# A change to a kernel

A Trainium2 kernel in Tile for eight cores. Each change is traced through the code before it is run; then its result is given, and at the end why.

## The inputs

From the reference program:

~~~python
D_MODEL = 1024
BATCH = 1
SEQ = 1024
DEPTH = 2
N_A_LAYERS = DEPTH // 2
N_B_LAYERS = DEPTH - N_A_LAYERS
HEAD_DIM = 64
MIX_WIDTH = D_MODEL
MEM_HEADS = 4
MEM_WIDTH = MEM_HEADS * HEAD_DIM
N_MEM = 256
LRU_WIDTH = MIX_WIDTH - MEM_WIDTH
LRU_BLOCKS = 6
LRU_BLOCK = LRU_WIDTH // LRU_BLOCKS
CONV_WIDTH = 4
LRU_C = 8.0
SWA_Q_HEADS = (MIX_WIDTH - MEM_WIDTH) // HEAD_DIM
SWA_KV_HEADS = 4
SWA_GROUP = SWA_Q_HEADS // SWA_KV_HEADS
KV_WIDTH = SWA_KV_HEADS * HEAD_DIM
WINDOW = 128
BLOCK = 128
ROPE_DIM = HEAD_DIM // 4
ROPE_THETA = 500000.0
D_FF = -(-8 * D_MODEL // (3 * 256)) * 256
A_IN_WIDTH = 2 * LRU_WIDTH + MEM_WIDTH
B_IN_WIDTH = SWA_Q_HEADS * HEAD_DIM + MEM_WIDTH
EPS = 1e-6
NEG_INF = -1e30
kernel_name = "hybrid_rglru_swa_sink_yoco"
_drawn_inputs = setup_float32
def setup_float32(seed: int = 0) -> dict:
    key = jax.random.key(0)
    ks = jax.random.split(key, 24)
    def nrm(k, shape, scale):
        return jax.random.normal(k, shape, dtype=jnp.float32) * scale
    def gain(k, shape):
        return 1.0 + 0.05 * jax.random.normal(k, shape, dtype=jnp.float32)
    u = jax.random.uniform(ks[14], (N_A_LAYERS, LRU_WIDTH), dtype=jnp.float32,
                           minval=0.81, maxval=0.998)
    a0 = jnp.sqrt(u)
    lru_lambda = jnp.log(a0) - jnp.log1p(-a0)
    return {
        "x": nrm(ks[0], (BATCH, SEQ, D_MODEL), 1.0),
        "mem": nrm(ks[1], (BATCH, N_MEM, D_MODEL), 1.0),
        "norm_mix_pre": gain(ks[2], (DEPTH, D_MODEL)),
        "norm_mix_post": gain(ks[3], (DEPTH, D_MODEL)),
        "norm_ffn_pre": gain(ks[4], (DEPTH, D_MODEL)),
        "norm_ffn_post": gain(ks[5], (DEPTH, D_MODEL)),
        "mem_norm": gain(ks[6], (D_MODEL,)),
        "w_mem_kv": nrm(ks[7], (DEPTH, D_MODEL, 2 * MEM_WIDTH), D_MODEL ** -0.5),
        "w_in_a": nrm(ks[8], (N_A_LAYERS, D_MODEL, A_IN_WIDTH), D_MODEL ** -0.5),
        "conv_w": nrm(ks[9], (N_A_LAYERS, CONV_WIDTH, LRU_WIDTH), CONV_WIDTH ** -0.5),
        "conv_b": nrm(ks[10], (N_A_LAYERS, LRU_WIDTH), 0.02),
        "w_gate_r": nrm(ks[11], (N_A_LAYERS, LRU_BLOCKS, LRU_BLOCK, LRU_BLOCK), LRU_BLOCK ** -0.5),
        "b_gate_r": nrm(ks[12], (N_A_LAYERS, LRU_WIDTH), 0.02),
        "w_gate_i": nrm(ks[13], (N_A_LAYERS, LRU_BLOCKS, LRU_BLOCK, LRU_BLOCK), LRU_BLOCK ** -0.5),
        "b_gate_i": nrm(ks[15], (N_A_LAYERS, LRU_WIDTH), 0.02),
        "lru_lambda": lru_lambda,
        "norm_kv": gain(ks[16], (D_MODEL,)),
        "w_kv_shared": nrm(ks[17], (D_MODEL, 2 * KV_WIDTH), D_MODEL ** -0.5),
        "w_in_b": nrm(ks[18], (N_B_LAYERS, D_MODEL, B_IN_WIDTH), D_MODEL ** -0.5),
        "sinks": nrm(ks[19], (N_B_LAYERS, SWA_Q_HEADS), 1.0),
        "w_out": nrm(ks[20], (DEPTH, MIX_WIDTH, D_MODEL), MIX_WIDTH ** -0.5),
        "w_ffn_in": nrm(ks[21], (DEPTH, D_MODEL, 2 * D_FF), D_MODEL ** -0.5),
        "w_ffn_out": nrm(ks[22], (DEPTH, D_FF, D_MODEL), D_FF ** -0.5),
    }
def setup_float32(seed=0):
    import zlib
    import numpy as np
    out = dict(_drawn_inputs(seed))
    spreads = {}
    factors = {'mem_norm': 2.816, 'b_gate_r': 8.0, 'b_gate_i': 7.689, 'sinks': 18.023, 'norm_kv': 7.444}
    for name, (base, spread) in spreads.items():
        noise = np.random.default_rng([zlib.crc32(name.encode()), seed]).standard_normal(out[name].shape)
        drawn = base * np.exp(spread * noise) if base else spread * noise
        out[name] = __import__('jax').numpy.asarray(drawn.astype(out[name].dtype))
    for name, factor in factors.items():
        out[name] = (out[name] * factor).astype(out[name].dtype)
    return out
def setup_inputs():
    return {k: jnp.asarray(v).astype(jnp.bfloat16) for k, v in setup_float32(0).items()}
~~~

## The kernel

This version passes the check below.

~~~python
from contextlib import ExitStack
import numpy as np
import ml_dtypes
from concourse import bass, mybir
from concourse.libnrt import PhysicalAddress
from concourse.replica_groups import get_dma_mask_from_physical, logical_to_physical_core_id
BF = mybir.dt.bfloat16
F32 = mybir.dt.float32
ALU = mybir.AluOpType
ACTF = mybir.ActivationFunctionType
AX = mybir.AxisListType
POOL = mybir.EngineType.Pool
G8 = [list(range(8))]
EPS = 1e-6
D = 1024
FF = 2816
FH = FF // 2
GROUPS = [(0, 4), (4, 4), (8, 3)]
def input_shard_spec():
    return {}
def _consts():
    bf = ml_dtypes.bfloat16
    ident = np.eye(128, dtype=np.float32).astype(bf)
    per = np.zeros((8, 128, 80), np.float32)
    for r in range(8):
        p, h = r // 2, r % 2
        for b in range(3):
            for s in range(8):
                on = 1.0 if (s % 2 == h and s < 2 * p) else 0.0
                i = b * 8 + s
                if s == 0:
                    per[r, :, i] = 0.0
                    per[r, :, 24 + i] = 0.0
                else:
                    per[r, :, i] = on
                    per[r, :, 24 + i] = 1.0 - on
                per[r, :, 48 + i] = on
        per[r, :, 72] = 0.5 if p == 0 else 0.0
        per[r, :, 73] = 1.0 if p > 0 else 0.0
        per[r, :, 74] = 1.0 - h
        per[r, :, 75] = float(h)
    q = np.arange(128)[:, None]
    c = np.arange(256)[None, :]
    rel = q + 128 - c
    ok = (rel >= 0) & (rel < 128)
    mask = np.zeros((8, 128, 256), np.float32)
    for r in range(8):
        o = ok & ((r > 0) | (c >= 128))
        mask[r] = np.where(o, 0.0, -1e30)
    inv = 1.0 / (500000.0 ** (np.arange(0, 16, 2, dtype=np.float32) / np.float32(16)))
    ang = np.arange(1024, dtype=np.float32)[:, None] * inv[None, :].astype(np.float32)
    cs, sn = np.cos(ang), np.sin(ang)
    rope = np.concatenate([cs, cs, sn, sn], axis=1).astype(np.float32)
    return ident, per, mask.astype(bf), rope
def kernel(tc, ins, outs):
    nc = tc.nc
    ident_np, per_np, mask_np, rope_np = _consts()
    c_ident = nc.inline_tensor(ident_np, name="c_ident")
    c_per = nc.inline_tensor(per_np, name="c_per")
    c_mask = nc.inline_tensor(mask_np, name="c_mask")
    c_rope = nc.inline_tensor(rope_np, name="c_rope")
    pid = nc.sync.partition_id()
    hh = pid % 2
    pp = pid // 2
    es = ExitStack()
    const = es.enter_context(tc.sbuf_pool(name="const", bufs=1))
    wts = es.enter_context(tc.sbuf_pool(name="wts", bufs=1))
    ffw = es.enter_context(tc.sbuf_pool(name="ffw", bufs=1))
    act = es.enter_context(tc.sbuf_pool(name="act", bufs=1))
    rcv = es.enter_context(tc.sbuf_pool(name="rcv", bufs=1))
    psA = es.enter_context(tc.psum_pool(name="psA", bufs=8))
    def bankA(name="bA"):
        return psA.tile([128, 512], F32, name=name, tag="bA")
    def bankAh(name="bAh"):
        return psA.tile([128, 1024], BF, name=name, tag="bA")
    def mm(out, l, r, start, stop, **k):
        return nc.tensor.matmul(out, lhsT=l, rhs=r, start=start, stop=stop, **k)
    SYNC = mybir.DependencyInfo(mybir.DependencyClass.Sync, mybir.DependencyReason.DATA)
    def behind(i, j):
        tc.add_manual_dep(i.ins, j.ins.name, SYNC, reason="pace loads")
    recent = []
    def ld(out, in_, pace=0, after=None):
        i = nc.sync.dma_start(out=out, in_=in_)
        if pace and len(recent) >= pace:
            behind(i, recent[-pace])
        if after is not None:
            behind(i, after)
        recent.append(i)
        return i
    carry_g = rcv.tile([128, 8, 6], F32, name="carry_g")
    rmix = rcv.tile([128, 2, D], BF, name="rmix")
    rhn = [rcv.tile([128, 8, 128], BF, name=f"rhn{l}") for l in range(2)]
    rff = [rcv.tile([128, D], BF, name=f"rff{l}") for l in range(2)]
    rkv = rcv.tile([128, 768], BF, name="rkv")
    rout = rcv.tile([128, 8, D], BF, name="rout")
    rdum = rcv.tile([128, 24], BF, name="rdum")
    mes = ExitStack()
    ma = mes.enter_context(tc.sbuf_pool(name="mixa", bufs=1))
    warm = const.tile([128, 1], F32, name="warm")
    nc.vector.memset(warm[:], 0.0)
    nc.scalar.preload_act_table_set("natural_log_exp_and_others")
    wz = const.tile([128, 512], BF, name="wz")
    nc.vector.memset(wz[:], 0.0)
    x2 = ma.tile([128, 2, D], BF, name="x2", tag="x2")
    xh = act.tile([128, D], BF, name="xh", tag="ho")
    xs = ins["x"][0]
    for t in range(2):
        ld(x2[:, t, :], xs[bass.ds(pp * 256 + t * 128, 128), :])
    ld(xh[0:3, :], xs[bass.ds((pp * 256 + 1021) % 1024, 3), :])
    sc = nc.scalar.dma_start
    ident = const.tile([128, 128], BF, name="ident")
    sc(out=ident[:], in_=c_ident[:, :])
    vA = const.tile([16, 128], BF, name="vA")
    vB = const.tile([56, 128], BF, name="vB")
    vC = const.tile([24, 128], BF, name="vC")
    sc(out=vA[:], in_=ins["norm_mix_pre"].rearrange("l (k p) -> (l k) p", p=128))
    sc(out=vB[0:24, :], in_=ins["conv_w"][0].rearrange("j (b p) -> (j b) p", p=128))
    gq = nc.gpsimd.dma_start
    for i, n in enumerate(["conv_b", "b_gate_r", "b_gate_i", "lru_lambda"]):
        gq(out=vB[24 + 6 * i:30 + 6 * i, :], in_=ins[n][0].rearrange("(b p) -> b p", p=128))
    gq(out=vB[48:56, :], in_=ins["mem_norm"].rearrange("(k p) -> k p", p=128))
    gq(out=vC[0:16, :], in_=ins["norm_ffn_pre"].rearrange("l (k p) -> (l k) p", p=128))
    gq(out=vC[16:24, :], in_=ins["norm_kv"].rearrange("(k p) -> k p", p=128))
    wA = wts.tile([128, 8, 1024], BF, name="wA0", tag="wA")
    wina = ins["w_in_a"][0].rearrange("(k p) c -> p k c", p=128)
    for kh in range(2):
        ld(wA[:, kh * 4:kh * 4 + 4, 0:384], wina[:, kh * 4:kh * 4 + 4, bass.ds(hh * 384, 384)])
    per = const.tile([128, 80], F32, name="per")
    ld(per[:], c_per[bass.ds(pid, 1), :, :].rearrange("o p c -> p (o c)"))
    wg = wts.tile([128, 2, 3, 128], BF, name="wg")
    ld(wg[:, 0], ins["w_gate_r"][0][bass.ds(hh * 3, 3)].rearrange("b i j -> i b j"))
    ld(wg[:, 1], ins["w_gate_i"][0][bass.ds(hh * 3, 3)].rearrange("b i j -> i b j"))
    mem = [act.tile([128, D], BF, name=f"mem{t}", tag="xn", bufs=2) for t in range(2)]
    for t in range(2):
        ld(mem[t][:], ins["mem"][0][t * 128:(t + 1) * 128, :])
    ld(wA[:, :, 384:768], wina[:, :, bass.ds(768 + hh * 384, 384)])
    wmkv = ins["w_mem_kv"]
    wmk0 = wts.tile([128, 8, 2, 128], BF, name="wmk0")
    ld(wmk0[:, :, 0, :], wmkv[0].rearrange("(k p) c -> p k c", p=128)[:, :, bass.ds(hh * 128, 128)])
    ld(wA[:, :, 768:896], wina[:, :, bass.ds(1536 + hh * 128, 128)])
    ld(wmk0[:, :, 1, :], wmkv[0].rearrange("(k p) c -> p k c", p=128)[:, :, bass.ds(256 + hh * 128, 128)])
    wO = wts.tile([128, 8, D], BF, name="wO0", tag="wO")
    ld(wO[:, 0:3, :], ins["w_out"][0][bass.ds(hh * 384, 384), :].rearrange("(k p) c -> p k c", p=128))
    ld(wO[:, 3, :], ins["w_out"][0][bass.ds(768 + hh * 128, 128), :])
    xo = act.tile([128, D], BF, name="xo")
    ld(xo[:], xs[bass.ds(pid * 128, 128), :])
    wM = wts.tile([128, 8, 512], BF, name="wM0", tag="wM")
    ld(wM[:], wmkv[1].rearrange("(k p) c -> p k c", p=128))
    gpost = [None] * 4
    def load_gpost(i, after=None):
        g = const.tile([128, D], BF, name=f"gpost{i}", tag="gpost", bufs=2)
        ld(g[:], ins["norm_mix_post" if i % 2 == 0 else "norm_ffn_post"][i // 2:i // 2 + 1, :].broadcast_to([128, D]),
           pace=2, after=after)
        gpost[i] = g
    def load_win(l, after={}):
        win = ffw.tile([128, 8, 2, FH], BF, name=f"win{l}", tag="win")
        src = ins["w_ffn_in"][l].rearrange("(k p) c -> p k c", p=128)
        i = 0
        for (t0, n) in GROUPS:
            for g in range(2):
                for kh in range(4):
                    ld(win[:, kh * 2:kh * 2 + 2, g, t0 * 128:(t0 + n) * 128],
                       src[:, kh * 2:kh * 2 + 2, bass.ds(g * FF + hh * FH + t0 * 128, n * 128)], pace=3,
                       after=after.get(i))
                    i += 1
        return win
    def load_wout(l, after=None):
        wout = ffw.tile([128, 11, D], BF, name=f"wou{l}", tag="wou")
        srco = ins["w_ffn_out"][l][bass.ds(hh * FH, FH), :].rearrange("(k p) c -> p k c", p=128)
        for a in range(0, 11, 2):
            b = min(a + 2, 11)
            ld(wout[:, a:b, :], srco[:, a:b, :], pace=2, after=after)
        return wout
    identf = const.tile([128, 128], F32, name="identf")
    onesf = const.tile([128, 128], F32, name="onesf")
    nc.gpsimd.memset(onesf[:], 1.0)
    mhalf = const.tile([128, 1], F32, name="mhalf")
    nc.gpsimd.memset(mhalf[:], -0.5)
    nc.gpsimd.tensor_copy(identf[:], ident[:])
    zz = const.tile([128, 256], F32, name="zz")
    nc.gpsimd.memset(zz[:], 0.0)
    diag = const.tile([128, 12, 128], BF, name="diag")
    def columns(v, n, name):
        ps = bankAh()
        nc.tensor.transpose(ps[:, 0:n], v[:], ident[0:n, 0:n])
        o = const.tile([128, n], F32, name=name)
        nc.vector.tensor_copy(o[:], ps[:, 0:n])
        return o
    uid = [0]
    last_junk = [None]
    def sq_sum(src, n=128):
        uid[0] += 1
        ss = act.tile([128, 4], F32, name=f"ss{uid[0]}", tag="ss", bufs=4)
        junk = act.tile([128, D], BF, name=f"jk{uid[0]}", tag="jk", bufs=1)
        o = 0
        for i, s in enumerate(src):
            w = s.shape[-1]
            nc.scalar.activation(junk[0:n, o:o + w], s, ACTF.Square, accum_out=ss[0:n, i:i + 1])
            o += w
        last_junk[0] = junk
        return ss
    def rstd_of(src, n=128):
        ss = sq_sum(src, n)
        r = act.tile([128, 1], F32, name=f"rs{uid[0]}", tag="rs", bufs=8)
        c = ss[0:n, 0:1]
        if len(src) == 3:
            nc.gpsimd.tensor_scalar(c, c, ss[0:n, 1:2], None, op0=ALU.add)
        if len(src) == 1:
            nc.gpsimd.tensor_scalar(c, c, float(D * EPS), None, op0=ALU.add)
        else:
            m = len(src) - 1
            nc.gpsimd.tensor_scalar(c, c, ss[0:n, m:m + 1], float(D * EPS), op0=ALU.add, op1=ALU.add)
        nc.gpsimd.tensor_tensor(r[0:n], ss[0:n, 0:1], mhalf[0:n], op=ALU.pow)
        return r
    def transposed(xn, n=128):
        o = []
        for a, b in ((0, 5), (5, 8)):
            ps = bankAh()
            for k in range(a, b):
                nc.tensor.transpose(ps[:, (k - a) * n:(k - a + 1) * n], xn[0:n, k * 128:(k + 1) * 128], ident[0:n, 0:n])
            o.append(ps[:, 0:(b - a) * n].rearrange("p (k t) -> p k t", k=b - a))
        return o
    def gain_evac(out, ps, g):
        nc.vector.tensor_tensor(out, ps, g.unsqueeze(2).broadcast_to(list(ps.shape)), op=ALU.mult)
    def gain_evac2(out, ps, g, both=False):
        gain_evac(out[:, 0:5, :], ps[0], g[:, 0:5])
        if both:
            gain_evac(out[:, 5:8, :], ps[1], g[:, 5:8])
            return
        for k in range(5, 8):
            nc.scalar.activation(out[:, k, :], ps[1][:, k - 5, :], ACTF.Copy, scale=g[:, k:k + 1])
    def keep_warm(src, n):
        ps = bankA()
        for i in range(n):
            mm(ps[:, 0:src.shape[-1]], wz[:, 0:128], src, True, True)
    HALF = [slice(0, 512), slice(512, 1024)]
    PART = [slice(0, 640), slice(640, 1024)]
    TRI = [slice(0, 512), slice(512, 768), slice(768, 1024)]
    def post(l, halves, base, outs_, parts=HALF):
        r = rstd_of([halves(i) for i in range(len(parts))])
        gm = act.tile([128, D], F32, name=f"gm{l}", tag="pt", bufs=1)
        for i, s in enumerate(parts):
            nc.vector.scalar_tensor_tensor(gm[:, s], halves(i), 32.0, gpost[l][:, s], op0=ALU.mult, op1=ALU.mult)
        def write(o, which=(0, 1)):
            for s in [PART[i] for i in which]:
                nc.vector.scalar_tensor_tensor(o[:, s], gm[:, s], r[:], base[:, s], op0=ALU.mult, op1=ALU.add)
        for o in outs_:
            write(o)
        return write
    def normed2(h):
        r = rstd_of([h[:, s] for s in PART])
        keep_warm(last_junk[0][:, 512:1024], 6)
        uid[0] += 1
        r32 = act.tile([128, 1], F32, name=f"rr{uid[0]}", tag="rs", bufs=8)
        xn = act.tile([128, D], BF, name=f"xn{uid[0]}", tag="xn", bufs=2)
        nc.vector.tensor_scalar(xn[:, 0:640], h[:, 0:640], r[:], 32.0, op0=ALU.mult, op1=ALU.mult)
        nc.gpsimd.tensor_scalar(r32[:], r[:], 32.0, None, op0=ALU.mult)
        nc.scalar.activation(xn[:, 640:1024], h[:, 640:1024], ACTF.Copy, scale=r32[:])
        return xn
    with tc.collective(
        replica_groups=G8,
        shared_outs=[carry_g[:], rmix[:], rhn[0][:], rhn[1][:], rff[0][:], rff[1][:], rkv[:], rout[:], rdum[:]],
        sems=8,
    ) as cc:
        S_CAR, S_MIX, S_HN0, S_HN1, S_FF0, S_FF1, S_KV, S_OUT = cc.sems
        def share_engines(base, target, node, want):
            ph = [logical_to_physical_core_id(base + r, node, trn_type="TRN2") for r in range(8)]
            masks = [get_dma_mask_from_physical(ph[r], ph[target]) for r in range(8)]
            load = [0] * 16
            res = {}
            for r in sorted(range(8), key=lambda r: (bin(masks[r]).count("1"), r)):
                es_ = sorted((e for e in range(16) if masks[r] >> e & 1), key=lambda e: (load[e], e))[:want]
                for e in es_:
                    load[e] += 1
                res[r] = es_
            return res
        def p2p(sem, fn, n=256, eng=16, gather=False):
            for arm in tc.SwitchCoreId([POOL], n=n):
                lg = arm.logical
                rank = lg % 8
                ps = arm.pa.phys
                used = 0
                todo = fn(rank)
                transfers = []
                for (target, src, dst, *want_) in todo:
                    pd = logical_to_physical_core_id(lg - rank + target, arm.node_id_4 & 1, trn_type="TRN2")
                    free = get_dma_mask_from_physical(ps, pd) & ~used
                    want = want_[0] if want_ else eng // len(todo)
                    es_ = [e for e in range(16) if free >> e & 1][:want]
                    if gather:
                        es_ = share_engines(lg - rank, target, arm.node_id_4 & 1, want)[rank]
                    m = sum(1 << e for e in es_)
                    used |= m
                    pa = PhysicalAddress.from_phys(pd)
                    transfers.append(bass.RemoteDMATransfer(
                        dma_engine_mask=m, srcs=[src],
                        dsts=[bass.Dst(dst, rid=pa.rid, pnc=pa.pnc, write_sem=sem.sem)],
                        alu_op=bass.HOSTGEN_ALU_COPY))
                if transfers:
                    cc.remote_dma_fused(transfers)
        def mem_scores(pool, q_of, k_of, nm_):
            ps = [bankA() for b in range(2)]
            for c in range(2):
                for b in range(2):
                    mm(ps[b][:, c * 256:(c + 1) * 256], q_of(b, c), k_of(b, c), True, True)
            return ps
        def mem_soft(pool, ps, nm_, pr):
            nm = pool.tile([128, 4], F32, name=nm_ + "nm")
            for b in range(2):
                nc.vector.tensor_reduce(nm[:, 2 * b:2 * b + 2], ps[b][:].rearrange("p (u m) -> p u m", u=2), axis=AX.X,
                                        op=ALU.max, negate=True)
            sm = pool.tile([128, 4], F32, name=nm_ + "sm")
            for u in range(4):
                nc.scalar.activation(pr[:, u, :], ps[u // 2][:, (u % 2) * 256:(u % 2 + 1) * 256], ACTF.Exp,
                                     bias=nm[:, u:u + 1], accum_out=sm[:, u:u + 1])
            return pr, sm
        def mem_scale(pr, sm):
            nc.vector.reciprocal(sm[:], sm[:])
            for u in range(4):
                nc.vector.tensor_scalar(pr[:, u, :], pr[:, u, :], sm[:, u:u + 1], None, op0=ALU.mult)
        def mem_out(pr, pT, v_of, out_of):
            pt = bankAh()
            for u in range(4):
                for m in range(2):
                    i = u * 2 + m
                    nc.tensor.transpose(pt[:, i * 128:(i + 1) * 128], pr[:, u, m * 128:(m + 1) * 128], ident[:])
            nc.vector.tensor_copy(pT.rearrange("p a b -> p (a b)"), pt[:])
            po = bankA()
            for c in range(2):
                for b in range(2):
                    for m in range(2):
                        mm(po[b * 64:(b + 1) * 64, c * 128:(c + 1) * 128], v_of(b, c, m), pT[:, (b * 2 + c) * 2 + m, :],
                           m == 0, m == 1)
            nc.scalar.copy(out_of, po[:, 0:256])
        def rows_diag(rs, widths, name):
            out = []
            for i, (r, w) in enumerate(zip(rs, widths)):
                dg = ma.tile([128, 128], F32, name=f"{name}d{i}", tag="dg", bufs=3)
                nc.vector.tensor_scalar(dg[0:w, 0:w], identf[0:w, 0:w], r[0:w], 32.0, op0=ALU.mult, op1=ALU.mult)
                out.append(dg)
            return out
        def rows(dgs, widths):
            ps = bankA()
            o = 0
            for dg, w in zip(dgs, widths):
                mm(ps[:, o:o + w], onesf[0:w, :], dg[0:w, 0:w], True, True)
                o += w
            return ps
        man = tc.manual_schedule(engines={mybir.EngineType.PE, mybir.EngineType.DVE, mybir.EngineType.Activation, POOL})
        man.__enter__()
        pack = ffw.tile([128, 11, D], BF, name="pack", tag="wou")[:].rearrange("p a b -> p (a b)")
        hn = pack[:, 0:2080].rearrange("p (k t) -> p k t", k=8)
        xr = ma.tile([128, 3, 260], BF, name="xr")
        xc = ma.tile([128, 3, 256], BF, name="xc")
        memT = pack[:, 2080:4128].rearrange("p (k t) -> p k t", k=8)
        R0 = ma.tile([128, 260], F32, name="R0")
        keep_warm(wz[:], 9)
        rx = [None] * 3
        xt = []
        ssh = act.tile([128, 1], F32, name="ssh")
        jh = act.tile([128, D], F32, name="jh", tag="f")
        rx[0] = act.tile([128, 1], F32, name="rsh")
        nc.vector.scalar_tensor_tensor(jh[0:3, :], xh[0:3, :], 1.0, xh[0:3, :], op0=ALU.mult, op1=ALU.mult, accum_out=ssh[0:3, :])
        for t in range(2):
            rx[1 + t] = rstd_of([x2[:, t, :]])
            xt.append(transposed(x2[:, t, :]))
            if t == 0:
                vecA = columns(vA, 16, "vecA")
                g_mix = [vecA[:, 0:8], vecA[:, 8:16]]
                gain_evac2(hn[:, :, 3:131], xt[0], g_mix[0], both=True)
        nc.gpsimd.tensor_scalar(ssh[0:3, :], ssh[0:3, :], float(D * EPS), None, op0=ALU.add)
        nc.gpsimd.tensor_tensor(rx[0][0:3], ssh[0:3, :], mhalf[0:3], op=ALU.pow)
        hps = bankAh()
        for k in range(8):
            nc.tensor.transpose(hps[:, k * 4:k * 4 + 3], xh[0:3, k * 128:(k + 1) * 128], ident[0:3, 0:3])
        gain_evac2(hn[:, :, 131:259], xt[1], g_mix[0])
        gain_evac(hn[:, :, 0:3], hps[:, 0:32].rearrange("p (k t) -> p k t", k=8)[:, :, 0:3], g_mix[0])
        keep_warm(wz[:], 4)
        vec = columns(vB, 56, "vecB")
        g_mem = vec[:, 48:56]
        v8 = vec[:, 0:48].rearrange("p (g b) -> p g b", g=8)
        sel = const.tile([128, 8, 3], F32, name="sel")
        nc.vector.tensor_scalar(sel[:], v8[:, :, 0:3], per[:, 74:75], None, op0=ALU.mult)
        nc.vector.scalar_tensor_tensor(sel[:], v8[:, :, 3:6], per[:, 75:76], sel[:], op0=ALU.mult, op1=ALU.add)
        cb, b_r, b_i, lam = (sel[:, 4 + i, :] for i in range(4))
        xr_ps = []
        def proj_xr(b):
            ps = bankA()
            for k in range(8):
                mm(ps[:, 0:259], wA[:, k, b * 128:(b + 1) * 128], hn[:, k, 0:259], k == 0, k == 7)
            xr_ps.append(ps)
        def scale_xr(b):
            nc.vector.tensor_tensor(xr[:, b, 0:259], xr_ps[b][:, 0:259], R0[:, 0:259], op=ALU.mult)
        dgx = rows_diag(rx, (3, 128, 128), "R0")
        for b in range(3):
            for j in range(4):
                i = j * 3 + b
                e = nc.gpsimd if (b, j) in ((1, 2), (1, 3), (2, 0), (2, 1), (2, 2), (2, 3)) else nc.vector
                e.tensor_scalar(diag[:, i, :], ident[:], sel[:, j, b:b + 1], None, op0=ALU.mult)
        rm = [None] * 2
        mt = [None] * 2
        proj_xr(0)
        psR = rows(dgx, (3, 128, 128))
        proj_xr(1)
        rm[0] = rstd_of([mem[0][:]])
        l1 = const.tile([128, 3], F32, name="l1")
        nc.scalar.activation(l1[:], lam, ACTF.Abs)
        nc.scalar.activation(l1[:], l1[:], ACTF.Exp, scale=-1.0)
        nc.scalar.activation(l1[:], l1[:], ACTF.Ln, bias=1.0)
        nc.scalar.activation(R0[:, 0:3], psR[:, 0:3], ACTF.Copy, scale=per[:, 73:74])
        nc.scalar.copy(R0[:, 3:259], psR[:, 3:259])
        rm[1] = rstd_of([mem[1][:]])
        nc.gpsimd.memset(rout[:], 0.0)
        nc.scalar.activation(warm[:], warm[:], ACTF.Tanh)
        ls4 = const.tile([128, 3], F32, name="ls4")
        hb = const.tile([128, 6], F32, name="hb")
        nc.vector.tensor_scalar(hb[:].rearrange("p (g b) -> p g b", g=2), sel[:, 5:7, :], 0.5, None, op0=ALU.mult)
        def f32tile(tag, name, **k):
            return act.tile([128, D], F32, name=name, tag=tag, **k)[:, 0:768].rearrange("p (b t) -> p b t", b=3)
        tr = ma.tile([128, 3, 256], BF, name="tr")
        ti = ma.tile([128, 3, 256], BF, name="ti")
        av = f32tile("h", "av", bufs=2)
        uu = f32tile("h", "uu", bufs=2)
        mu = f32tile("pt", "mu")
        hl = f32tile("f", "hl")
        srs = ma.tile([128, 3], F32, name="srs")
        csend = ma.tile([128, 6], F32, name="csend")
        def conv(b):
            ps2 = bankA()
            for j in range(4):
                mm(ps2[:, 0:256], diag[:, j * 3 + b, :], xr[:, b, j:j + 256], j == 0, j == 3)
            nc.vector.tensor_scalar(xc[:, b, :], ps2[:, 0:256], cb[:, b:b + 1], None, op0=ALU.add)
        def gates(b):
            ps = bankA()
            for gi in range(2):
                mm(ps[:, gi * 256:gi * 256 + 256], wg[:, gi, b, :], xc[:, b, :], True, True)
            nc.scalar.activation(tr[:, b, :], ps[:, 0:256], ACTF.Tanh, bias=hb[:, b:b + 1], scale=0.5,
                                 accum_out=srs[:, b:b + 1])
            nc.scalar.activation(av[:, b, :], tr[:, b, :], ACTF.Exp, bias=ls4[:, b:b + 1], scale=ls4[:, b:b + 1])
            nc.scalar.activation(ti[:, b, :], ps[:, 256:512], ACTF.Tanh, bias=hb[:, 3 + b:4 + b], scale=0.5)
        def gate_fin(b):
            m = mu[:, b, :]
            nc.vector.scalar_tensor_tensor(m, av[:, b, :], -1.0, av[:, b, :], op0=ALU.mult, op1=ALU.mult)
            nc.vector.tensor_scalar(m, m, -1.0, 1.0, op0=ALU.max, op1=ALU.add)
            nc.vector.scalar_tensor_tensor(uu[:, b, :], ti[:, b, :], 1.0, xc[:, b, :], op0=ALU.add, op1=ALU.mult)
        nc.vector.tensor_scalar(ls4[:], lam, 0.0, None, op0=ALU.min)
        nc.vector.tensor_tensor(ls4[:], ls4[:], l1[:], op=ALU.subtract)
        nc.vector.tensor_scalar(ls4[:], ls4[:], 4.0, None, op0=ALU.mult)
        gps = []
        gts = []
        gg = ma.tile([128, 3, 256], BF, name="gg")
        yT = ma.tile([128, 4, 256], BF, name="yT")
        def gate_proj(b):
            ps = bankA()
            for k in range(8):
                mm(ps[:, 0:256], wA[:, k, 384 + b * 128:512 + b * 128], hn[:, k, 3:259], k == 0, k == 7)
            gps.append(ps)
        def gate_in(b):
            gt = ma.tile([128, 256], F32, name="gt", tag="gt", bufs=3)
            nc.vector.tensor_tensor(gt[:], gps[b][:, 0:256], R0[:, 3:259], op=ALU.mult)
            gts.append(gt)
        def mem_up(t):
            gain_evac(memT[:, 0:5, t * 128:(t + 1) * 128], mt[t][0], g_mem[:, 0:5])
            gain_evac(memT[:, 5:8, t * 128:(t + 1) * 128], mt[t][1], g_mem[:, 5:8])
        scale_xr(0)
        conv(0)
        scale_xr(1)
        proj_xr(2)
        gates(0)
        conv(1)
        scale_xr(2)
        gate_proj(0)
        gates(1)
        conv(2)
        gate_proj(1)
        gates(2)
        gate_proj(2)
        mt[0] = transposed(mem[0][:])
        psq = bankA()
        for k in range(8):
            mm(psq[:, 0:256], wA[:, k, 768:896], hn[:, k, 3:259], k == 0, k == 7)
        mt[1] = transposed(mem[1][:])
        keep_warm(wz[:], 7)
        gate_fin(0)
        gate_fin(1)
        dgm = rows_diag(rm, (128, 128), "Rm")
        sg = ma.tile([128, 3], F32, name="sg")
        nc.vector.scalar_tensor_tensor(sg[:], srs[:], 256.0, ls4[:], op0=ALU.add, op1=ALU.mult)
        nc.scalar.activation(csend[:, 0:3], sg[:], ACTF.Exp)
        gate_fin(2)
        for b in range(3):
            nc.scalar.activation(mu[:, b, :], mu[:, b, :], ACTF.Sqrt, scale=0.25)
        for b in range(3):
            gate_in(b)
        def mult_u(b, e):
            nc.vector.tensor_tensor(mu[:, b, 0:1], mu[:, b, 0:1], per[:, 72:73], op=ALU.max)
            e.tensor_tensor(uu[:, b, :], uu[:, b, :], mu[:, b, :], op=ALU.mult)
        def scan0(b):
            nc.vector.tensor_tensor_scan(hl[:, b, :], av[:, b, :], uu[:, b, :], 0.0, op0=ALU.mult, op1=ALU.add)
        mult_u(0, nc.vector)
        mult_u(1, nc.gpsimd)
        scan0(0)
        mult_u(2, nc.vector)
        scan0(1)
        scan0(2)
        cl = nc.vector.tensor_copy(csend[:, 3:6].unsqueeze(2), hl[:, :, 255:256])
        inc = cc.remote_dma_broadcast_einops(carry_g[:], csend[:], remote_sem=S_CAR, repeat="R p f -> S p R f")
        for b in range(3):
            nc.scalar.activation(gg[:, b, :], gts[b][:], ACTF.Gelu_apprx_tanh)
        nc.scalar.preload_act_table_set("exp_and_others")
        mem_up(0)
        mem_up(1)
        psRm = rows(dgm, (128, 128))
        Rm = act.tile([128, 260], F32, name="Rm")
        nc.vector.tensor_copy(Rm[:, 0:256], psRm[:, 0:256])
        mkT0 = ma.tile([128, 256], F32, name="mkT0")
        mv0 = ma.tile([128, 2, 128], BF, name="mv0")
        mqT = ma.tile([128, 256], F32, name="mqT")
        nc.vector.scalar_tensor_tensor(mqT[:], psq[:, 0:256], 0.125, R0[:, 3:259], op0=ALU.mult, op1=ALU.mult)
        psk = bankA()
        for k in range(8):
            mm(psk[:, 0:256], wmk0[:, k, 0, :], memT[:, k, :], k == 0, k == 7)
        nc.vector.tensor_tensor(mkT0[:], psk[:, 0:256], Rm[:, 0:256], op=ALU.mult)
        psc = mem_scores(ma, lambda b, c: mqT[b * 64:(b + 1) * 64, c * 128:(c + 1) * 128],
                         lambda b, c: mkT0[b * 64:(b + 1) * 64, :], "m0")
        psv0 = bankA()
        for t in range(2):
            for k in range(8):
                mm(psv0[:, t * 128:t * 128 + 128], memT[:, k, t * 128:(t + 1) * 128], wmk0[:, k, 1, :],
                   k == 0, k == 7)
        keep_warm(wz[:], 6)
        pr, sm = mem_soft(ma, psc, "m0", pack[:, 4128:5152].rearrange("p (u m) -> p u m", u=4))
        for t in range(2):
            nc.vector.tensor_scalar(mv0[:, t, :], psv0[:, t * 128:t * 128 + 128], rm[t][:], 32.0,
                                    op0=ALU.mult, op1=ALU.mult)
        cc.wait_inc(S_CAR, inc, acquire=[carry_g[:]])
        ca = ma.tile([128, 3, 8], F32, name="ca")
        cbt = ma.tile([128, 3, 8], F32, name="cbt")
        v3 = lambda o: per[:, o:o + 24].rearrange("p (b s) -> p b s", b=3)
        nc.vector.tensor_tensor(ca[:], carry_g[:, :, 0:3].rearrange("p s b -> p b s"), v3(0), op=ALU.mult)
        nc.vector.tensor_tensor(cbt[:], carry_g[:, :, 3:6].rearrange("p s b -> p b s"), v3(48), op=ALU.mult)
        nc.vector.tensor_tensor(ca[:], ca[:], v3(24), op=ALU.add)
        cs = ma.tile([128, 3, 8], F32, name="cs")
        nc.vector.tensor_tensor_scan(cs[:].rearrange("p b s -> p (b s)"), ca[:].rearrange("p b s -> p (b s)"),
                                     cbt[:].rearrange("p b s -> p (b s)"), 0.0, op0=ALU.mult, op1=ALU.add)
        def scan1(b, e):
            nc.vector.tensor_tensor_scan(hl[:, b, :], av[:, b, :], uu[:, b, :], cs[:, b, 7:8], op0=ALU.mult, op1=ALU.add)
            e.tensor_tensor(yT[:, b, :], hl[:, b, :], gg[:, b, :], op=ALU.mult)
        scan1(0, nc.gpsimd)
        nc.vector.reciprocal(sm[:], sm[:])
        for u in range(4):
            nc.scalar.activation(pr[:, u, :], pr[:, u, :], ACTF.Copy, scale=sm[:, u:u + 1])
        scan1(1, nc.gpsimd)
        scan1(2, nc.vector)
        keep_warm(wz[:], 3)
        mem_out(pr, pack[:, 5152:6176].rearrange("p (u m) -> p u m", u=8), lambda b, c, m: mv0[:, m, b * 64:(b + 1) * 64], yT[:, 3, :])
        part = ma.tile([128, 2, D], BF, name="part", tag="x2")
        cps = []
        psw = [[bankA() for n in range(2)] for t in range(2)]
        for t in range(2):
            for n in range(2):
                for k in range(4):
                    mm(psw[t][n][:], yT[:, k, t * 128:(t + 1) * 128], wO[:, k, n * 512:(n + 1) * 512], k == 0, k == 3)
                cps.append((nc.vector.tensor_copy if n == 0 else nc.scalar.copy)(part[:, t, HALF[n]], psw[t][n][:]))
        p2p(S_MIX, lambda r: [(r - r % 2 + t, part[:, t, :], rmix[:, r % 2, :]) for t in range(2)], n=128)
        load_gpost(0, after=cl)
        win0 = load_win(0, after={12: cps[-2]})
        mkT1 = act.tile([128, 2, 256], BF, name="mkT1")
        mv1 = act.tile([128, 2, 256], BF, name="mv1")
        psk = bankA()
        for j in range(2):
            for k in range(8):
                mm(psk[:, j * 256:(j + 1) * 256], wM[:, k, j * 128:(j + 1) * 128], memT[:, k, :], k == 0, k == 7)
        psv = bankA()
        for t in range(2):
            for k in range(8):
                mm(psv[:, t * 256:(t + 1) * 256], memT[:, k, t * 128:(t + 1) * 128], wM[:, k, 256:512],
                   k == 0, k == 7)
        vec = columns(vC, 24, "vecC")
        g_ffn = [vec[:, 0:8], vec[:, 8:16]]
        g_kv = vec[:, 16:24]
        r32m = act.tile([128, 2], F32, name="r32m")
        for t in range(2):
            nc.gpsimd.tensor_scalar(r32m[:, t:t + 1], rm[t][:], 32.0, None, op0=ALU.mult)
        Rm_, psk_, psv_ = Rm, psk, psv
        def mem1_up():
            nc.vector.tensor_tensor(mkT1[:], psk_[:].rearrange("p (j t) -> p j t", j=2),
                                    Rm_[:, 0:256].unsqueeze(1).broadcast_to([128, 2, 256]), op=ALU.mult)
            for t in range(2):
                nc.scalar.activation(mv1[:, t, :], psv_[:, t * 256:(t + 1) * 256], ACTF.Copy, scale=r32m[:, t:t + 1])
        cc.wait_inc(S_MIX, 16, acquire=[rmix[:]])
        mes.close()
        keep_warm(wz[:], 14)
        mixed = act.tile([128, D], F32, name="mixed", tag="f")
        for s in PART:
            nc.vector.tensor_tensor(mixed[:, s], rmix[:, 0, s], rmix[:, 1, s], op=ALU.add)
        h1 = act.tile([128, D], F32, name="h1", tag="h", bufs=2)
        post(0, lambda i: mixed[:, PART[i]], xo, [h1], parts=PART)
        def ffn(l, h_in, win, S_HN, S_FF, fp, later):
            xn = normed2(h_in)
            hT = fp.tile([128, 8, 128], BF, name=f"hT{l}")
            gain_evac2(hT, transposed(xn), g_ffn[l])
            p2p(S_HN, lambda r: [(r ^ 1, hT[:], rhn[l][:])], n=128)
            if l == 0:
                mem1_up()
            mids = []
            wout = None
            for who, src in enumerate((hT, rhn[l])):
                if who == 1:
                    cc.wait_inc(S_HN, 16, acquire=[rhn[l][:]])
                mid = fp.tile([128, 11, 128], BF, name=f"mid{l}{who}")
                for (t0, n) in GROUPS:
                    pg = bankA()
                    pu = bankA()
                    for i in range(n):
                        f = (t0 + i) * 128
                        for g, ps in enumerate((pg, pu)):
                            for k in range(8):
                                m_ = mm(ps[:, i * 128:(i + 1) * 128], win[:, k, g, f:f + 128], src[:, k, :],
                                        k == 0, k == 7)
                                if wout is None:
                                    wout = later(m_)
                    sl = fp.tile([128, 512], BF, name="sl", tag="sl", bufs=2)
                    nc.scalar.activation(sl[:, 0:n * 128], pg[:, 0:n * 128], ACTF.Silu)
                    nc.vector.tensor_tensor(mid[:, t0:t0 + n, :].rearrange("p a b -> p (a b)"), sl[:, 0:n * 128],
                                            pu[:, 0:n * 128], op=ALU.mult)
                mids.append(mid)
            if l == 0:
                nc.scalar.preload_act_table(ACTF.Exp)
            fpart = fp.tile([128, D], BF, name=f"fp{l}")
            def outp(mid, evac):
                for c in TRI:
                    w = c.stop - c.start
                    ps = bankA()
                    for k in range(11):
                        mm(ps[:, 0:w], mid[:, k, :], wout[:, k, c], k == 0, k == 10)
                    evac(c, ps[:, 0:w])
            outp(mids[1], lambda c, ps: nc.scalar.copy(fpart[:, c], ps))
            p2p(S_FF, lambda r: [(r ^ 1, fpart[:], rff[l][:])], n=128)
            cc.wait_inc(S_FF, 16, acquire=[rff[l][:]])
            f = act.tile([128, D], F32, name=f"f{l}", tag="f")
            outp(mids[0], lambda c, ps: nc.vector.tensor_tensor(f[:, c], ps, rff[l][:, c], op=ALU.add))
            if l == 0:
                keep_warm(wz[:], 8)
            return f
        L1 = {}
        def later0(m_):
            w = load_wout(0, after=m_)
            load_gpost(1)
            wkv = wts.tile([128, 8, 512], BF, name="wkv", tag="wM")
            ld(wkv[:], ins["w_kv_shared"].rearrange("(k p) c -> p k c", p=128), pace=2)
            wB = wts.tile([128, 8, 1024], BF, name="wB", tag="wA")
            for i in range(4):
                ld(wB[:, 2 * i:2 * i + 2], ins["w_in_b"][0].rearrange("(k p) c -> p k c", p=128)[:, 2 * i:2 * i + 2], pace=2)
            wO1 = wts.tile([128, 8, D], BF, name="wO1", tag="wO")
            for i in range(4):
                ld(wO1[:, 2 * i:2 * i + 2, :],
                   ins["w_out"][1][256 * i:256 * i + 256, :].rearrange("(g d) c -> d g c", d=128), pace=2)
            rope = const.tile([128, 32], F32, name="rope")
            ld(rope[:], c_rope[bass.ds(pid * 128, 128), :], pace=2)
            msk = const.tile([128, 256], BF, name="msk")
            ld(msk[:], c_mask[bass.ds(pid, 1), :, :].rearrange("o p c -> p (o c)"), pace=2)
            snk = const.tile([128, 12], BF, name="snk")
            ld(snk[:], ins["sinks"][0:1, :].broadcast_to([128, 12]), pace=2)
            L1.update(wkv=wkv, wB=wB, wO1=wO1, rope=rope, msk=msk, snk=snk)
            return w
        with tc.sbuf_pool(name="ff0", bufs=1, reuse_waits="tile") as fp:
            f0 = ffn(0, h1, win0, S_HN0, S_FF0, fp, later0)
            load_gpost(2)
            win1 = load_win(1)
        wkv, wB, wO1, rope, msk, snk = (L1[k] for k in ("wkv", "wB", "wO1", "rope", "msk", "snk"))
        h2 = act.tile([128, D], F32, name="h2", tag="h", bufs=2)
        h2b = act.tile([128, D], BF, name="h2b", tag="xn", bufs=2)
        write_h = post(1, lambda i: f0[:, TRI[i]], h1, [h2b], parts=TRI)
        with tc.sbuf_pool(name="mixb", bufs=1, reuse_waits="tile") as mb:
            snf = mb.tile([128, 12], F32, name="snf")
            nsk = mb.tile([128, 12], F32, name="nsk")
            nc.gpsimd.tensor_copy(snf[:], snk[:])
            nc.gpsimd.tensor_scalar(nsk[:], snf[:], -1.0, None, op0=ALU.mult)
            r2 = rstd_of([h2b[:, s] for s in PART])
            xt = transposed(h2b[:])
            hk = mb.tile([128, 8, 128], BF, name="hk")
            hq = mb.tile([128, 8, 128], BF, name="hq")
            gain_evac2(hk, xt, g_kv)
            gain_evac2(hq, xt, g_mix[1])
            rk = mb.tile([128, 2], F32, name="rk")
            rops = mb.tile([128, 2, 32], F32, name="rops")
            for i, f in enumerate((32.0, 4.0)):
                nc.gpsimd.tensor_scalar(rk[:, i:i + 1], r2[:], f, None, op0=ALU.mult)
                nc.gpsimd.tensor_scalar(rops[:, i, :], rope[:], r2[:], f, op0=ALU.mult, op1=ALU.mult)
            def do_rope(ps, H, i, dst):
                A = mb.tile([128, 8, 16], F32, name="rA", tag="rA", bufs=2)
                B = mb.tile([128, 8, 16], F32, name="rB", tag="rB", bufs=2)
                A, B = A[:, 0:H], B[:, 0:H]
                nc.vector.tensor_tensor(A, ps[:, :, 0:16], rops[:, i, 0:16].unsqueeze(1).broadcast_to([128, H, 16]), op=ALU.mult)
                nc.vector.tensor_tensor(B, ps[:, :, 0:16], rops[:, i, 16:32].unsqueeze(1).broadcast_to([128, H, 16]), op=ALU.mult)
                nc.vector.tensor_tensor(dst[:, :, 0:8], A[..., 0:8], B[..., 8:16], op=ALU.subtract)
                nc.vector.tensor_tensor(dst[:, :, 8:16], A[..., 8:16], B[..., 0:8], op=ALU.add)
            heads = lambda ap: ap.rearrange("p (h d) -> p h d", d=64)
            def proj(src, w, c0, n):
                ps = bankA()
                for k in range(8):
                    mm(ps[:, 0:n], src[:, k, :], w[:, k, c0:c0 + n], k == 0, k == 7)
                return ps
            kvx = mb.tile([128, 768], BF, name="kvx")
            ksb = mb.tile([128, 256], BF, name="ksb")
            qsb = mb.tile([128, 1024], BF, name="qsb")
            qT = mb.tile([128, 8, 128], BF, name="qT")
            oT = mb.tile([128, 8, 128], BF, name="oT")
            def q_up(j0, j1, eng):
                ps = bankAh()
                for j in range(j0, j1):
                    nc.tensor.transpose(ps[:, (j - j0) * 128:(j - j0 + 1) * 128], qsb[:, j * 128:(j + 1) * 128], ident[:])
                eng(qT[:, j0:j1, :].rearrange("p a b -> p (a b)"), ps[:, 0:(j1 - j0) * 128])
            def q_in(ps, c0):
                nc.vector.tensor_scalar(qsb[:, c0:c0 + 256], ps[:, 0:256], rk[:, 1:2], None, op0=ALU.mult)
                do_rope(heads(ps[:, 0:256]), 4, 1, heads(qsb[:, c0:c0 + 256]))
            psk = proj(hk, wkv, 0, 256)
            write_h(h2, (0,))
            nc.vector.tensor_scalar(ksb[:], psk[:, 0:256], rk[:, 0:1], None, op0=ALU.mult)
            do_rope(heads(psk[:, 0:256]), 4, 0, heads(ksb[:]))
            psv = proj(hk, wkv, 256, 256)
            nc.scalar.activation(kvx[:, 512:768], psv[:, 0:256], ACTF.Copy, scale=rk[:, 0:1])
            write_h(h2, (1,))
            psq0 = proj(hq, wB, 0, 256)
            kt = bankAh()
            for n in range(4):
                for d in range(2):
                    nc.tensor.transpose(kt[d * 64:(d + 1) * 64, n * 128:(n + 1) * 128], ksb[:, n * 64:(n + 1) * 64], ident[:])
            nc.vector.tensor_copy(kvx[:, 0:512], kt[:, 0:512])
            p2p(S_KV, lambda r: [((r + 1) % 8, kvx[:], rkv[:])], n=256, eng=8)
            q_in(psq0, 0)
            psq1 = proj(hq, wB, 256, 256)
            q_in(psq1, 256)
            psm_ = proj(hq, wB, 768, 256)
            nc.scalar.activation(qsb[:, 768:1024], psm_[:, 0:256], ACTF.Copy, scale=rk[:, 1:2])
            psq2 = proj(hq, wB, 512, 256)
            q_up(6, 8, nc.scalar.copy)
            psc = mem_scores(mb, lambda b, c: qT[b * 64:(b + 1) * 64, 6 + c, :],
                             lambda b, c: mkT1[b * 64:(b + 1) * 64, c, :], "m1")
            q_up(0, 4, nc.vector.tensor_copy)
            prb = ffw.tile([128, 11, D], BF, name="pack1", tag="wou")[:].rearrange("p a b -> p (a b)")[:, 0:4096].rearrange(
                "p (h m) -> p h m", h=16)
            nmx = mb.tile([128, 16], F32, name="nmx")
            sme = mb.tile([128, 16], F32, name="sme")
            es_ = mb.tile([128, 16], F32, name="es")
            rsm = mb.tile([128, 16], F32, name="rsm")
            osb = mb.tile([128, 1024], BF, name="osb")
            sps = {3: psc}
            def scores_own(i):
                ps = [bankA() for b in range(2)]
                sps[i] = ps
                for b in range(2):
                    mm(ps[b][:], ident[:], msk[:].unsqueeze(1).broadcast_to([128, 2, 256]), True, False, skip_group_check=True)
                scores_half(i, kvx, 128, False)
            def scores_half(i, kk, off, last):
                for c in range(2):
                    for b in range(2):
                        h = 4 * i + 2 * c + b
                        kv = h // 3
                        o = c * 256 + off
                        mm(sps[i][b][:, o:o + 128], qT[b * 64:(b + 1) * 64, h // 2, :],
                           kk[b * 64:(b + 1) * 64, kv * 128:(kv + 1) * 128], False, last and c == 1, skip_group_check=True)
            def soft_max(i):
                for b in range(2):
                    cs_ = slice(4 * i + b, 4 * i + b + 3, 2)
                    nc.vector.tensor_reduce(nmx[:, cs_], sps[i][b][:].rearrange("p (h m) -> p h m", h=2), axis=AX.X,
                                            op=ALU.max, negate=True)
                if i < 3:
                    cs_ = slice(4 * i, 4 * i + 4)
                    nc.vector.tensor_tensor(nmx[:, cs_], nmx[:, cs_], nsk[:, cs_], op=ALU.min)
                    nc.gpsimd.tensor_tensor(es_[:, cs_], snf[:, cs_], nmx[:, cs_], op=ALU.add)
            def soft_exp(i):
                for b in range(2):
                    for c in range(2):
                        h = 4 * i + 2 * c + b
                        nc.scalar.activation(prb[:, h, :], sps[i][b][:, c * 256:(c + 1) * 256], ACTF.Exp,
                                             bias=nmx[:, h:h + 1], accum_out=sme[:, h:h + 1])
                if i < 3:
                    nc.scalar.activation(es_[:, 4 * i:4 * i + 4], es_[:, 4 * i:4 * i + 4], ACTF.Exp)
            def pv(i, eng):
                pt = bankAh()
                for u in range(4):
                    for m in range(2):
                        j = u * 2 + m
                        nc.tensor.transpose(pt[:, j * 128:(j + 1) * 128], prb[:, 4 * i + u, m * 128:(m + 1) * 128], ident[:])
                pT = mb.tile([128, 8, 128], BF, name="pT", tag="pT", bufs=2)
                eng(pT[:].rearrange("p a b -> p (a b)"), pt[:])
                cs_ = slice(4 * i, 4 * i + 4)
                if i < 3:
                    nc.gpsimd.tensor_tensor(sme[:, cs_], sme[:, cs_], es_[:, cs_], op=ALU.add)
                nc.vector.reciprocal(rsm[:, cs_], sme[:, cs_])
                po = bankA()
                for u in range(4):
                    kv = (4 * i + u) // 3
                    for m in range(2):
                        if i == 3:
                            v = mv1[:, m, u * 64:(u + 1) * 64]
                        else:
                            v = (rkv, kvx)[m][:, 512 + kv * 64:512 + (kv + 1) * 64]
                        mm(po[:, u * 64:(u + 1) * 64], pT[:, u * 2 + m, :], v, m == 0, m == 1)
                nc.vector.tensor_tensor(heads(osb[:, i * 256:(i + 1) * 256]), heads(po[:, 0:256]),
                                        rsm[:, cs_].unsqueeze(2).broadcast_to([128, 4, 64]), op=ALU.mult)
            def o_up(i, eng):
                ps = bankAh()
                for j in range(2):
                    nc.tensor.transpose(ps[:, j * 128:(j + 1) * 128], osb[:, (2 * i + j) * 128:(2 * i + j + 1) * 128], ident[:])
                eng(oT[:, 2 * i:2 * i + 2, :].rearrange("p a b -> p (a b)"), ps[:, 0:256])
            soft_max(3)
            scores_own(0)
            soft_exp(3)
            q_in(psq2, 512)
            cc.wait_inc(S_KV, 8, acquire=[rkv[:]])
            scores_half(0, rkv, 0, True)
            soft_max(0)
            soft_exp(0)
            q_up(4, 6, nc.vector.tensor_copy)
            scores_own(1)
            scores_half(1, rkv, 0, True)
            soft_max(1)
            soft_exp(1)
            pv(3, nc.vector.tensor_copy)
            scores_own(2)
            scores_half(2, rkv, 0, True)
            keep_warm(wz[:], 3)
            soft_max(2)
            soft_exp(2)
            pv(0, nc.vector.tensor_copy)
            o_up(3, nc.vector.tensor_copy)
            keep_warm(wz[:], 3)
            pv(1, nc.vector.tensor_copy)
            o_up(0, nc.vector.tensor_copy)
            keep_warm(wz[:], 3)
            pv(2, nc.vector.tensor_copy)
            o_up(1, nc.scalar.copy)
            psm = [bankA() for n in range(2)]
            def w_out(j, n, first, last):
                mm(psm[n][:], oT[:, j, :], wO1[:, j, n * 512:(n + 1) * 512], first, last)
            for j in (6, 7, 0, 1, 2, 3):
                for n in range(2):
                    w_out(j, n, j == 6, False)
            o_up(2, nc.vector.tensor_copy)
            for n in range(2):
                for j in (4, 5):
                    w_out(j, n, False, j == 5)
            keep_warm(wz[:], 8)
            h3 = act.tile([128, D], F32, name="h3", tag="h", bufs=2)
            post(2, lambda i: psm[i][:], h2, [h3])
        def later1(m_):
            w = load_wout(1, after=m_)
            load_gpost(3)
            return w
        with tc.sbuf_pool(name="ff1", bufs=1, reuse_waits="tile") as fp:
            for step in range(2):
                p2p(S_OUT, lambda r: [(r, wz[:, 0:8], rdum[:, 8 * step:8 * step + 8], 16)] if r else [], n=256)
            f1 = ffn(1, h3, win1, S_HN1, S_FF1, fp, later1)
        ho = act.tile([128, D], BF, name="ho", tag="ho")
        post(3, lambda i: f1[:, TRI[i]], h3, [ho], parts=TRI)
        man.__exit__(None, None, None)
        p2p(S_OUT, lambda r: [(0, ho[:], rout[:, r, :], 4)], n=256, gather=True)
        cc.wait_inc(S_OUT, 32, acquire=[rout[:]])
    for i in range(4):
        (nc.sync if i % 2 == 0 else nc.scalar).dma_start(
            out=outs[0][0, i * 256:(i + 1) * 256, :].rearrange("(r p) f -> p r f", p=128), in_=rout[:, 2 * i:2 * i + 2, :])
    es.close()
~~~

## The check

Each version is built for the chip and then run in the instruction-level simulator with its race detector on. The run must end, and the outputs must be finite and agree with the reference within bounds. A version can fail by a data race, a semaphore race, a deadlock, NaN or inf, wrong values, a read of memory that it has not written, or a refusal by the build. The simulator fills memory that was never written with NaN and refuses most reads of bytes that still belong to an earlier tile. Tile gives a tile its slot at its first write; tiles of one tag take their slots in the order in which the code first writes them, while other ready work may be reordered; a deadlock over slots is found when the kernel is built.

## Change 1, to the kernel above

~~~diff
--- before.py
+++ after.py
@@ -93,7 +93,7 @@
     rff = [rcv.tile([128, D], BF, name=f"rff{l}") for l in range(2)]
     rkv = rcv.tile([128, 768], BF, name="rkv")
     rout = rcv.tile([128, 8, D], BF, name="rout")
-    rdum = rcv.tile([128, 24], BF, name="rdum")
+    rdum = rcv.tile([128, 8], BF, name="rdum")
     mes = ExitStack()
     ma = mes.enter_context(tc.sbuf_pool(name="mixa", bufs=1))
     warm = const.tile([128, 1], F32, name="warm")
@@ -269,7 +269,9 @@
             load = [0] * 16
             res = {}
             for r in sorted(range(8), key=lambda r: (bin(masks[r]).count("1"), r)):
-                es_ = sorted((e for e in range(16) if masks[r] >> e & 1), key=lambda e: (load[e], e))[:want]
+                al = [e for e in range(16) if masks[r] >> e & 1]
+                st = len(al) // want
+                es_ = [al[(r + i * st) % len(al)] for i in range(want)]
                 for e in es_:
                     load[e] += 1
                 res[r] = es_
@@ -851,14 +853,14 @@
             load_gpost(3)
             return w
         with tc.sbuf_pool(name="ff1", bufs=1, reuse_waits="tile") as fp:
-            for step in range(2):
-                p2p(S_OUT, lambda r: [(r, wz[:, 0:8], rdum[:, 8 * step:8 * step + 8], 16)] if r else [], n=256)
+            for step in range(4):
+                p2p(S_OUT, lambda r: [(r, wz[:, 0:8], rdum[:], 16)] if r else [], n=256)
             f1 = ffn(1, h3, win1, S_HN1, S_FF1, fp, later1)
         ho = act.tile([128, D], BF, name="ho", tag="ho")
         post(3, lambda i: f1[:, TRI[i]], h3, [ho], parts=TRI)
         man.__exit__(None, None, None)
-        p2p(S_OUT, lambda r: [(0, ho[:], rout[:, r, :], 4)], n=256, gather=True)
-        cc.wait_inc(S_OUT, 32, acquire=[rout[:]])
+        p2p(S_OUT, lambda r: [(0, ho[:], rout[:, r, :], 8)], n=256, gather=True)
+        cc.wait_inc(S_OUT, 64, acquire=[rout[:]])
     for i in range(4):
         (nc.sync if i % 2 == 0 else nc.scalar).dma_start(
             out=outs[0][0, i * 256:(i + 1) * 256, :].rearrange("(r p) f -> p r f", p=128), in_=rout[:, 2 * i:2 * i + 2, :])
~~~

### Trace

1. The diff, hunk by hunk.
 - `rdum` shrinks from [128, 24] to [128, 8] BF (48 to 16 bytes per partition, pool `rcv`).
 - `share_engines` no longer picks the least-loaded engines. It takes `al[(r + i * st) % len(al)]` with `st = len(al) // want`.
 - The dummy loop runs 4 times instead of 2. Its destination becomes `rdum[:]` instead of `rdum[:, 8 * step:8 * step + 8]`.
 - The gather asks for 8 engines per rank instead of 4.
 - The wait on `S_OUT` goes from 32 to 64.
 - No PSUM bank and no pool tag is altered.

2. Shapes of the dummy. The source `wz[:, 0:8]` is [128, 8] BF and the destination `rdum[:]` is now [128, 8] BF, so they agree. `wz` is written by `nc.vector.memset(wz[:], 0.0)` near the start, so the source bytes exist. `rdum` remains in `shared_outs`. No line reads `rdum`, so its contents reach no output. The old slices needed columns 0 to 15 of 24. The new access stays in columns 0 to 7 of 8, so nothing is out of bounds.

3. Semaphore totals: does every rank reach 64 on `S_OUT`?
 - Rank 0: `if r else []` gives it no dummy. Eight ranks, itself included, each send `ho` with 8 engines, giving 8 × 8 = 64.
 - Rank 1: it targets itself (`(r, ...)`) four times with 16 engines, giving 4 × 16 = 64. Its `ho` goes to rank 0 and adds nothing locally.
 - Rank 7: the same, 64.
 - The earlier figures were 8 × 4 = 32 and 2 × 16 = 32, so the per-engine counting agrees with the passing constants. The totals close, provided each mask really has 8 or 16 bits.

4. Does the new selection give 8 distinct engines?
 - With `len(al) == 16`, `st` = 2. Rank 0 takes indices 0, 2, ..., 14, rank 1 takes 1, 3, ..., 15, and rank 7 takes 7, 9, 11, 13, 15, 1, 3, 5. Each has 8 distinct entries.
 - With `len(al) == 8`, `st` = 1. Rank 5 takes 5, 6, 7, 0, 1, 2, 3, 4, again 8 distinct.
 - With fewer than 8, `st` would be 0, one engine would repeat, and `sum(1 << e ...)` would carry into a wrong bit.
 - The masks come from `get_dma_mask_from_physical`, whose body is left out. The neighbour transfer of `S_KV` uses `eng=8` and waits for 8 for every r to r + 1, so those routes have at least 8. Routes 2 to 6 toward rank 0 are not bounded by a printed line. This stays a residual risk, not a finding.

5. The gather's destinations. Rank r writes `rout[:, r, :]` on rank 0: r = 0 fills slot 0, r = 3 slot 3, r = 7 slot 7. The slots are disjoint across ranks, and each [128, 1024] BF slot matches `ho`. More engines per sender only split the same bytes. The final stores read `rout` after `cc.wait_inc(S_OUT, 64, acquire=[rout[:]])`, and 64 on rank 0 requires all eight senders in full. On ranks 1 to 7 `rout` holds the `nc.gpsimd.memset(rout[:], 0.0)` bytes, so no unwritten read arises there.

6. Can the wait be met by the wrong increments? Only the dummies raise `S_OUT` on ranks 1 to 7, and only gather sends raise it on rank 0. A single wait asks for the whole sum. No partial value is tested, so mixed arrival of four dummies cannot satisfy it early. That suspicion closes on the total.

7. The destination of the four dummies. On rank 1 the trips are:
 - step 0: `wz[:, 0:8]` to `rdum[:]` on rank 1, 16 engines.
 - step 1: the same 128 × 16 bytes.
 - step 2: the same bytes.
 - step 3: the same bytes.
 Before the change, step 0 wrote columns 0:8 and step 1 wrote columns 8:16, which were disjoint. Now all four write one range. What orders the write of step 1 after that of step 0? Between the trips there is only `p2p` itself: an arm of `tc.SwitchCoreId([POOL], n=n)` and `cc.remote_dma_fused(transfers)`. No `wait_inc` stands in the loop. The first wait on `S_OUT` comes after the gather.

8. Does issue order from one Pool queue help? The Trainium skill, DMA: Bandwidth & Descriptors, says that descriptors on one engine's queue start in order but are pipelined. A later completion proves that an earlier one has finished reading, not writing, and nothing orders DMAs across the 16 engines. The ordering available is the completion semaphore, waited on before the next issue. Here that semaphore is `S_OUT`, and no trip waits on it. The identical source data makes the final bytes the same, but the accesses still overlap without order.

9. Could the dependency tracking serialize the trips? The destination is wrapped as `bass.Dst(dst, rid=pa.rid, pnc=pa.pnc, write_sem=sem.sem)`, a physical core's memory whose arrival is signalled only on the explicit semaphore. The kernel handles arrivals with explicit `wait_inc(..., acquire=[...])`. That indicates arrival is not taken from the tile history. Whether the builder also records a local write for a self target is not printed. The printed lines show no wait that covers landing of the first write.

10. Other effects. The two extra dummies are issued inside the `ff1` pool scope before `ffn(1, ...)` and read only `wz`, which is never rewritten, so there is no source hazard. They share the Pool queue with the later `p2p(S_HN1...)` and wait for no data from peers, so a cycle is unlikely. The space shrinks, and every operand lies in SBUF.

11. Weighing. The totals of 64 agree on all ranks, and the gather slots are disjoint. The fault met first, and on ranks 1 to 7 alike, is the overlap of four unordered self writes into `rdum[:]`, where slices used to keep them apart. A second, lesser risk is a mask with fewer than 8 engines. The forecast is that the race detector reports write against write on `rdum`. Doubt remains because the builder's handling of a self-targeted remote write is unseen.

Verdict before the run: it fails with a data race (chance of passing: 35 in 100).

### Result

The version failed with a data race.

~~~text
concourse.bass_interp.WorkerRaceCondition: Worker process crashed during simulation: 2 (exit code 1), 3 (exit code 1), 4 (exit code 1), 5 (exit code 1), 7 (exit code 1), 8 (exit code 1)
Worker 2 raised bass_rust.RaceCondition: Multi-core race on rdum_122: prior op issued by core 1, current op issued by core 1 (detected on core 1)
WRITE(rdum_122) without proper synchronization with prior op WRITE(rdum_122) that updates collective_7_88 to 16, but this WRITE only waited on collective_7_88 >= 0.
Prior Instruction I-2371 :  PL RemoteDMAHostgenTriggerAnt wait:S[monotonic_255]>=R[Pool_monotonic_255_cnt] out=[dt.bfloat16@rdum_122_set:[[8, 128], [1, 8]]] in=[dt.bfloat16@wz_129_set:[[512, 128], [1, 8]]] local_sem_update=SyncUpdate(sync_type='semaphore', id=131, ant_name='DMAHOSTGEN2_88', update_mode='sem-add-imm', update_value=16, update_reg=None) dma_engine_masks=[65535] alu_ops=[0] n_srcs=[1] n_dsts=[1] dst_core_ids=[5] dst_routing_ids=[0] dst_write_sems=[108] dst_write_sem_names=['collective_7_88'] src_core_ids=[256] src_read_sems=[256] src_read_sem_names=['']  layer=timed_kernel
Current Instruction I-2596 :  PL RemoteDMAHostgenTriggerAnt wait:S[monotonic_255]>=R[Pool_monotonic_255_cnt] out=[dt.bfloat16@rdum_122_set:[[8, 128], [1, 8]]] in=[dt.bfloat16@wz_129_set:[[512, 128], [1, 8]]] local_sem_update=SyncUpdate(sync_type='semaphore', id=132, ant_name='DMAHOSTGEN3_88', update_mode='sem-add-imm', update_value=16, update_reg=None) dma_engine_masks=[65535] alu_ops=[0] n_srcs=[1] n_dsts=[1] dst_core_ids=[5] dst_routing_ids=[0] dst_write_sems=[108] dst_write_sem_names=['collective_7_88'] src_core_ids=[256] src_read_sems=[256] src_read_sem_names=['']  layer=timed_kernel
Prior Instruction Traceback:
File "kernel.py", line 857, in kernel
p2p(S_OUT, lambda r: [(r, wz[:, 0:8], rdum[:], 16)] if r else [], n=256)
File "kernel.py", line 302, in p2p
cc.remote_dma_fused(transfers)
~~~

## Trying a fix

Step 7 found it. Prior I-2371 and current I-2596 both write `rdum_122` on core 1; the first raises `collective_7_88` to 16, the second waited only on >= 0. The shared destination `rdum[:]` is the faulty line; four unwaited trips need four disjoint slices, 32 columns.

~~~diff
--- before.py
+++ after.py
@@ -94,5 +94,5 @@
     rkv = rcv.tile([128, 768], BF, name="rkv")
     rout = rcv.tile([128, 8, D], BF, name="rout")
-    rdum = rcv.tile([128, 8], BF, name="rdum")
+    rdum = rcv.tile([128, 32], BF, name="rdum")
     mes = ExitStack()
     ma = mes.enter_context(tc.sbuf_pool(name="mixa", bufs=1))
@@ -855,5 +855,5 @@
         with tc.sbuf_pool(name="ff1", bufs=1, reuse_waits="tile") as fp:
             for step in range(4):
-                p2p(S_OUT, lambda r: [(r, wz[:, 0:8], rdum[:], 16)] if r else [], n=256)
+                p2p(S_OUT, lambda r: [(r, wz[:, 0:8], rdum[:, 8 * step:8 * step + 8], 16)] if r else [], n=256)
             f1 = ffn(1, h3, win1, S_HN1, S_FF1, fp, later1)
         ho = act.tile([128, D], BF, name="ho", tag="ho")
~~~

Columns 0:8, 8:16, 16:24 and 24:32 never meet, so no dummy write overlaps another, and both totals stay at 64. The tile needs 64 bytes per partition, 16 more than in the passing kernel, which padding to 32 bytes likely absorbs. The main risk is a route to rank 0 with fewer than 8 engines, where the strided pick would repeat one; the first race could have hidden that. Chance of passing: 83 in 100.

The patched version passed the check.

The run confirms that four separate slices clear the race and that both totals of 64 are reached; the patched version was not run on a chip. The patch cures the fault and adds no wait, so the four sends may still be in flight together. It gives up the single small `rdum`. Another cure would be to hold each send until the earlier one had landed. No other printed place shows the slip.

## Why change 1 failed

Two remote writes to the same bytes by different instructions, as here, need the first one's arrival to be waited for before the second is sent. The rule comes from the message; the Trainium skill's page DMA: Bandwidth & Descriptors agrees. In the kernel before the change, separate slices, not a wait, kept the sends apart. All four sends carry the same zeros from `wz`, and no line reads `rdum`, so on a chip these overlapping writes would do no harm. The patch removes the overlap that the message reports, but it changes no output.

The trace in hindsight. The forecast was right. Step 7 decided it, and step 8 backed it with the ordering rule. The totals of step 3 and the engine lists of step 4 hold on a recount. Step 9 left open whether the builder orders self-targeted sends; the message settles that it does not. Step 4 rested on the unprinted body of `get_dma_mask_from_physical`. The patched version keeps 8 engines per rank and passed. A mask below 8 bits would have left rank 0 short of 64, so that doubt is closed for the placement that the check builds.

To carry over. When several remote sends write the same bytes, check that each is held until the earlier one's arrival is known, even if nothing reads those bytes; otherwise give each send its own slice.
